# A change to a kernel

A Trainium2 kernel in raw Bass. Each change is traced through the code before it is run; then its result is given, and at the end why.

## The inputs

From the reference program:

~~~python
D_MODEL = 1024
BATCH = 1
SEQ = 512
DEPTH = 1
RMS_EPS = 1e-6
HG_HEADS = 4
HG_DK = 128
HG_DV = 128
HG_WIDTH = 512
HG_CHUNK = 64
RW_HEADS = 8
RW_HEAD = 64
RW_WIDTH = 512
RW_DECAY_LORA = 64
RW_AAA_LORA = 64
RW_GATE_LORA = 128
RW_GN_EPS = 64e-5
RW_COLS = 1792
IN_WIDTHS = (512, 512, 512, 512, 1792, 1024, 1024)
IN_COLS = 5888
PK_HEADS = 8
PK_DIM = 128
PK_HALF = 64
N_KEYS = 128
N_EXPERTS = 16384
PK_TOPK = 16
PEER_BLOCK = 128
PLE_DIM = 256
kernel_name = "hgrn2_rwkv7_peer_hybrid_block"
_drawn_inputs = setup_inputs
def setup_inputs(seed: int = 0) -> dict:
    key = jax.random.key(seed)
    ks = jax.random.split(key, 32)
    f32 = jnp.float32
    def nrm(k, shape, scale):
        return jax.random.normal(k, shape, f32) * scale
    def gain(k, shape):
        return 1.0 + 0.02 * jax.random.normal(k, shape, f32)
    return {
        "x": nrm(ks[0], (BATCH, SEQ, D_MODEL), 1.0),
        "p": nrm(ks[1], (DEPTH, BATCH, SEQ, PLE_DIM), 1.0),
        "norm_mix_w": gain(ks[2], (DEPTH, D_MODEL)),
        "w_in": nrm(ks[3], (DEPTH, D_MODEL, IN_COLS), D_MODEL ** -0.5),
        "hg_lb": nrm(ks[4], (DEPTH + 1, HG_WIDTH), 0.1),
        "hg_norm_w": gain(ks[5], (DEPTH, HG_WIDTH)),
        "rw_mu": jax.random.uniform(ks[6], (DEPTH, RW_COLS), f32),
        "rw_w0": jax.random.uniform(ks[7], (DEPTH, RW_WIDTH), f32, minval=-5.5, maxval=-0.5),
        "rw_w2": nrm(ks[8], (DEPTH, RW_DECAY_LORA, RW_WIDTH), 0.1),
        "rw_a0": nrm(ks[9], (DEPTH, RW_WIDTH), 0.1),
        "rw_a2": nrm(ks[10], (DEPTH, RW_AAA_LORA, RW_WIDTH), 0.1),
        "rw_g2": nrm(ks[11], (DEPTH, RW_GATE_LORA, RW_WIDTH), RW_GATE_LORA ** -0.5),
        "rw_k_k": 0.85 + nrm(ks[12], (DEPTH, RW_WIDTH), 0.02),
        "rw_k_a": gain(ks[13], (DEPTH, RW_WIDTH)),
        "rw_r_k": nrm(ks[14], (DEPTH, RW_WIDTH), 0.1),
        "rw_ln_w": gain(ks[15], (DEPTH, RW_WIDTH)),
        "rw_ln_b": nrm(ks[16], (DEPTH, RW_WIDTH), 0.02),
        "w_branch_hg": nrm(ks[17], (DEPTH, HG_WIDTH, D_MODEL), HG_WIDTH ** -0.5),
        "w_branch_rw": nrm(ks[18], (DEPTH, RW_WIDTH, D_MODEL), RW_WIDTH ** -0.5),
        "w_out": nrm(ks[19], (DEPTH, D_MODEL, D_MODEL), D_MODEL ** -0.5),
        "norm_ffn_w": gain(ks[20], (DEPTH, D_MODEL)),
        "peer_wq": nrm(ks[21], (DEPTH, D_MODEL, PK_HEADS * PK_DIM), D_MODEL ** -0.5),
        "peer_keys": nrm(ks[22], (DEPTH, 2, N_KEYS, PK_HALF), PK_HALF ** -0.5),
        "peer_u": nrm(ks[23], (DEPTH, N_EXPERTS, D_MODEL), D_MODEL ** -0.5),
        "peer_v": nrm(ks[24], (DEPTH, N_EXPERTS, D_MODEL), PK_HEADS ** -0.5),
        "norm_ple_w": gain(ks[25], (DEPTH, D_MODEL)),
        "ple_proj": nrm(ks[26], (DEPTH, PLE_DIM, D_MODEL), PLE_DIM ** -0.5),
        "ple_gate": nrm(ks[27], (DEPTH, D_MODEL, D_MODEL), D_MODEL ** -0.5),
        "final_norm_w": gain(ks[28], (D_MODEL,)),
    }
def setup_inputs(seed=0):
    import zlib
    import numpy as np
    out = dict(_drawn_inputs(seed))
    spreads = {}
    factors = {'hg_lb': 5.641,
     'hg_norm_w': 43.839,
     'rw_w2': 2.951,
     'rw_a0': 2.946,
     'rw_k_k': 126.347,
     'rw_k_a': 4.35,
     'rw_ln_w': 50.81,
     'rw_ln_b': 54.07,
     'norm_ple_w': 200.0,
     'final_norm_w': 20.478,
     'norm_ffn_w': 16.422}
    for name, (base, spread) in spreads.items():
        noise = np.random.default_rng([zlib.crc32(name.encode()), seed]).standard_normal(out[name].shape)
        drawn = base * np.exp(spread * noise) if base else spread * noise
        out[name] = __import__('jax').numpy.asarray(drawn.astype(out[name].dtype))
    for name, factor in factors.items():
        out[name] = (out[name] * factor).astype(out[name].dtype)
    return out
~~~

## The kernel

This version passes the check below. Parts that the changes do not touch are left out, as marked.

~~~python
from contextlib import ExitStack
import concourse.bass as bass
from concourse import mybir
F32 = mybir.dt.float32
I32 = mybir.dt.int32
U32 = mybir.dt.uint32
ALU = mybir.AluOpType
ACT = mybir.ActivationFunctionType
AX = mybir.AxisListType
P = 128
SEQ = 512
D = 1024
KD = D // P
NB = SEQ // P
EPS = 1e-6
GN_EPS = 64e-5
HG_HEADS = 4
RW_HEADS = 8
PAIRS = RW_HEADS // 2
RH = 64
LEVELS = [64, 32, 16, 8, 4, 2, 1]
STRIP = 256
RING = 3
PK_HEADS = 8
N_KEYS = 128
TOPK = 16
PLE = 256
CAND = [TOPK // (i + 1) for i in range(TOPK)]
N_CAND = sum(CAND)
EXP_HALF = 0.6065306597126334
# ... lines 31 to 36 stand in the diff
for _name, _n in [("norm_mix", 8), ("mu", 14), ("w0", 4), ("a0", 4), ("k_k", 4), ("k_a", 4), ("r_k", 4),
                  ("ln_w", 4), ("ln_b", 4), ("lb0", 4), ("lb1", 4), ("hg_norm", 4), ("norm_ple", 8)]:
    COLS[_name] = (_at, _n)
    _at += _n
N_COLS = _at
RW_STRIPS = [14, 10, 11, 8, 9, 12, 13]
FEATURE_STRIPS = RW_STRIPS + [0, 1, 2, 3, 6, 7]
TOKEN_STRIPS = [4, 5]
GATE_STRIPS = list(range(15, 23))
class Link:
    def __init__(self, eng, sem):
        self.eng, self.sem, self.n = eng, sem, 0
    def __call__(self, ins):
        ins.then_inc(self.sem, 1)
        self.n += 1
        self.eng.wait_ge(self.sem, self.n)
    def restart(self):
        self.eng.sem_clear(self.sem)
        self.n = 0
class Core:
    def __init__(self, nc, ctx):
        self.nc, self.phase_sems = nc, []
        self.const = ctx.enter_context(nc.sbuf_tensor("const", [P, 3072], F32))
        self.arena = ctx.enter_context(nc.sbuf_tensor("arena", [P, 97 * SLOT], F32))
        self.bank = [ctx.enter_context(nc.psum_tensor(f"bank{i}", [P, 512], F32)) for i in range(8)]
        at = 0
        def const(n):
            nonlocal at
            at += n
            return self.const[:, at - n:at]
        self.ident = const(P)
        self.ones_pair = const(P)
        self.ones_full = const(P)
        self.mask_t = const(len(LEVELS) * P).rearrange("p (l t) -> p l t", t=P)
        self.mask_n = const(len(LEVELS) * P).rearrange("p (l t) -> p l t", t=P)
        self.causal = const(2 * P).rearrange("p (a t) -> p a t", a=2)
        self.masks = self.const[:, 0:at]
        self.cols = const(N_COLS)
        self.lb = const(4)
        self.one_minus_lb = const(4)
        self.one_minus_ka = const(4)
        self.iota_cand = const(N_CAND)
        self.stats = const(64)
        self.zero_col = const(1)
    def sem(self, name):
        self.phase_sems.append(self.nc.alloc_semaphore(name=name))
        return self.phase_sems[-1]
    def end_phase(self):
# ... lines 85 to 99 left out
def make_constants(core, gp, made):
# ... lines 101 to 107 left out
    did(gp.affine_select(out=core.ident, in_=core.ident, pattern=[[-1, P]], compare_op=ALU.not_equal, fill=1.0,
# ... lines 109 to 119 left out
        for mask, half, lo in ((core.mask_t, 1, 0), (core.mask_n, 0, n_)):
# ... lines 121 to 126 left out
    did(gp.iota(core.iota_cand, pattern=[[1, N_CAND]], base=0, channel_multiplier=0,
                allow_small_or_imprecise_dtypes=True))
    assert n == N_CONSTANTS
def project(core, x, w_in_strips, params, w2, a2, g2):
    nc = core.nc
    m = mixer_inputs(core)
    bank = core.bank
# ... lines 134 to 186 left out
    with nc.Block() as block:
# ... lines 188 to 202 left out
        def _(pe):
# ... lines 204 to 206 left out
            for dk in range(KD):
                for b in range(NB):
                    if dk >= 2 and b == 0:
                        pe.wait_ge(h_ready, dk - 1)
                    ins = pe.transpose(bank[6 + dk % 2][:, b * P:(b + 1) * P], xs[:, b, dk * P:(dk + 1) * P], core.ident)
                ins.then_inc(turned, 1)
            pe.wait_ge(h_ready, KD)
            def strips(i, count):
                for s in range(count):
                    pe.wait_ge(strip_loaded[s], 16 * (i + 1))
                    for half in range(2):
                        tile = 2 * s + half
                        if not (isinstance(i, int) and i == 0):
# ... lines 220 to 256 left out
        def _(act):
# ... lines 258 to 264 left out
            for b in (0, 2):
                act.activation(xs[:, b, :], x_in[:, b, :], ACT.Copy, scale=rstd[:, b:b + 1]).then_inc(scaled_a, 1)
            act.wait_ge(loaded_p, 48)
            for dk in range(KD):
                act.wait_ge(turned, dk + 1)
                act.activation(m["h_t"][:, dk, :], bank[6 + dk % 2][:], ACT.Copy,
# ... lines 271 to 274 left out
            def take_rw(t):
# ... lines 276 to 278 left out
                act.activation(raw[t % 2][:, 1:SEQ + 1], bank[t % 6][:], ACT.Copy).then_inc(cols_taken, 1)
# ... lines 280 to 305 left out
            for j in range(12):
# ... lines 307 to 313 left out
                if not 4 <= j < 8:
                    dest = m["hq"][:, j, :] if j < 4 else m["hgo"][:, j - 8, :]
                    ins = act.activation(dest, bank[t % 6][:], ACT.Copy)
# ... lines 317 to 319 left out
            for t in range(n_feature, n_feature + 2 * NB):
                act.wait_ge(cols_ready, t + 1)
                s, b = divmod(t - n_feature, NB)
                act.activation(m["vh"][:, b, s * STRIP:(s + 1) * STRIP], bank[t % 6][:, 0:STRIP],
                               ACT.Copy).then_inc(cols_taken, 1)
        @block.vector
        def _(v):
# ... lines 327 to 337 left out
            v.tensor_scalar(mean, ssq, 1.0 / D, EPS, ALU.mult, ALU.add).then_inc(ms_ready, 1)
# ... lines 339 to 352 left out
            link(v.tensor_tensor(top, lb_t[:, 2, :], lb_t[:, 3, :], ALU.add))
            link(v.reciprocal(lb_t[:, 0, :], top))
            link(v.tensor_tensor(core.lb, lb_t[:, 2, :], lb_t[:, 0, :], ALU.mult))
            v.tensor_scalar(core.one_minus_lb, core.lb, -1.0, 1.0, ALU.mult, ALU.add)
            at, n = COLS["k_a"]
            link(v.tensor_scalar(core.one_minus_ka, core.cols[:, at:at + n], -1.0, 1.0, ALU.mult, ALU.add))
            def mix_shift(t):
# ... lines 360 to 362 left out
                v.scalar_tensor_tensor(out=dest, in0=diff[:, 0, :], scalar=core.col("mu", c),
                                       in1=raw[t % 2][:, 1:SEQ + 1], op0=ALU.mult, op1=ALU.add).then_inc(mixed, 1)
# ... lines 365 to 372 left out
            for j in range(PAIRS):
# ... lines 374 to 376 left out
                v.tensor_tensor_scan(m["cum"][:, j, :], chunk_ones, m["ld"][:, j, :], 0.0, ALU.mult, ALU.add)
            def finish_kk(j):
                a, k, kk = m["nb"][:, j, :], m["k"][:, j, :], m["kk"][:, j, :]
                v.wait_ge(lora_taken, 2 * j + 2)
                link(v.tensor_scalar(ka[:, 0, :], a, core.col("k_a", j), core.one_minus_ka[:, j:j + 1], ALU.mult, ALU.add))
# ... lines 382 to 391 left out
            for j in range(12):
# ... lines 393 to 399 left out
                elif j < 8:
                    h = j - 4
                    v.tensor_scalar(m["hcum"][:, h, :], sig[:, j % 2, :], core.one_minus_lb[:, h:h + 1],
                                    core.lb[:, h:h + 1], ALU.mult, ALU.add).then_inc(hg_used, 1)
                    v.wait_ge(hg_used, j + 1)
                    v.tensor_scalar(m["hk"][:, h, :], m["hcum"][:, h, :], -1.0, 1.0, ALU.mult,
                                    ALU.add).then_inc(f_ready, 1)
# ... lines 407 to 411 left out
            for h in range(HG_HEADS):
                ins = v.tensor_tensor_scan(m["hcum"][:, h, :], chunk_ones, ln_f[:, h, :], 0.0, ALU.mult, ALU.add)
            link(ins)
def mix(core):
    nc = core.nc
    m = mixer_inputs(core)
    bank = core.bank
# ... lines 419 to 461 left out
    with nc.Block() as block:
# ... lines 463 to 468 left out
        def _(act):
            act.wait_ge(first_state, 1)
            act.nop().then_inc(act_end, 1)
            with act.Fori(0, NB) as c:
# ... lines 473 to 476 left out
                act.activation(v_stage, m["v"][:, :, now], ACT.Copy).then_inc(s["staged"], 1)
                act.activation(v_h, m["vh"][:, bass.ds(c, 1), :], ACT.Copy)
                act.activation(k_stage, m["hk"][:, :, now], ACT.Copy).then_inc(s["staged"], 1)
# ... lines 480 to 488 left out
                act.activation(v_tok, heads_of(bank[6]), ACT.Copy).then_inc(s["tok_taken"], 1)
# ... lines 490 to 494 left out
                act.activation(k_tok, heads_of(bank[7]), ACT.Copy).then_inc(s["tok_taken"], 1)
                act.wait_ge(s["tok_ready"], after("tok_ready", c, 3))
                act.activation(b_tok, heads_of(bank[6]), ACT.Copy).then_inc(s["tok_taken"], 1)
                level_exp(2)
                act.wait_ge(s["tok_ready"], after("tok_ready", c, 4))
                act.activation(k_tok_h, heads_of(bank[7]), ACT.Copy).then_inc(s["tok_taken"], 1)
                for b in range(2):
                    act.wait_ge(s["x_first"], after("x_first", c, b + 1))
                    act.activation(x_n[:, 4 * b:4 * b + 4, :], heads_of(bank[head_bank["z"][b]]),
                                   ACT.Copy).then_inc(s["x_first_taken"], 1)
                for i in range(n_inv):
                    for b in range(2):
                        act.wait_ge(inv_y[b], c * n_inv + i + 1)
                        act.activation(y_sb[:, b], heads_of(bank[head_bank["y"][b]]),
                                       ACT.Copy).then_inc(inv_y_taken[b], 1)
# ... lines 510 to 512 left out
                for e in range(2):
                    ins = act.activation(rhs[:, 4 * e:4 * e + 4, :],
                                         bank[(2, 5)[e]][:, 0:PAIRS * RH].rearrange("p (j v) -> p j v", v=RH), ACT.Copy)
                ins.then_inc(s["rhs_taken"], 1)
                act.wait_ge(s["u_ready"], after("u_ready", c, 1))
                act.activation(u, bank[3][:].rearrange("p (h v) -> p h v", v=RH), ACT.Copy).then_inc(s["u_taken"], 1)
                act.wait_ge(s["hg_out"], after("hg_out", c, 1))
                act.activation(m["hq"][:, :, now], heads_of(bank[0]), ACT.Copy)
                act.wait_ge(s["out_ready"], after("out_ready", c, 1))
                act.activation(m["ld"][:, :, now], heads_of(bank[4]), ACT.Copy).then_inc(act_end, 1)
        @block.vector
        def _(v):
            link = Link(v, vector_link)
            v.wait_ge(first_state, 1)
            v.nop().then_inc(dve_end, 1)
            with v.Fori(0, NB) as c:
# ... lines 529 to 570 left out
                for j in range(PAIRS):
# ... lines 572 to 578 left out
                    if j == 0:
                        v.wait_ge(s["hg_scores"], after("hg_scores", c, 1))
                        v.tensor_tensor(att_t, heads_of(bank[0]), core.ident.unsqueeze(1).to_broadcast([P, HG_HEADS, P]),
                                        ALU.mult).then_inc(s["hg_att"], 1)
                    if j % 2 == 1:
# ... lines 584 to 587 left out
                        v.tensor_tensor(x_t[:, heads, :], x_t[:, heads, :],
                                        core.ident.unsqueeze(1).to_broadcast([P, 4, P]), ALU.add).then_inc(s["xt_first"], 1)
# ... lines 590 to 607 left out
                for h in range(HG_HEADS):
                    v.scalar_tensor_tensor(out=state_h[:, h, :], in0=state_h[:, h, :], scalar=e_inter[:, h, P - 1:P],
                                           in1=heads_of(bank[1])[:, h, :], op0=ALU.mult, op1=ALU.add)
                v.wait_ge(s["state_ready"], after("state_ready", c, 1))
                link(v.tensor_tensor(state, state_0, bank[6][:, 0:PAIRS * RH].rearrange("p (j v) -> p j v", v=RH), ALU.add))
# ... lines 613 to 615 left out
        def _(pe):
            pe.wait_ge(first_state, 1)
            pe.nop().then_inc(pe_end, 1)
            with pe.Fori(0, NB) as c:
# ... lines 620 to 623 left out
                def turn(src, to):
                    for j in range(4):
                        ins = pe.transpose(bank[to][:, j * P:(j + 1) * P], src[:, j, :], core.ident)
# ... lines 627 to 658 left out
                for b in range(2):
# ... lines 660 to 662 left out
                    for j in range(4):
                        ins = pe.transpose(bank[head_bank["z"][b]][:, j * P:(j + 1) * P], x_t[:, 4 * b + j, :], core.ident)
# ... lines 665 to 734 left out
                pe.nop().then_inc(pe_end, 1)
def finish(core, x, w_in_strips, g2, w_branch_hg, w_branch_rw, w_out, norm_ffn, wq):
    nc = core.nc
    m = mixer_inputs(core)
    bank = core.bank
# ... lines 740 to 748 left out
    x2 = core.slots(41, 8, D)[:, X2_AT[0], :]
# ... lines 750 to 787 left out
    with nc.Block() as block:
        @block.sync
        def _(sp):
# ... lines 791 to 804 left out
            sp.dma_start(x2, x[0:P, :]).then_inc(x_loaded, 16)
# ... lines 806 to 808 left out
        def _(pe):
# ... lines 810 to 853 left out
            for half in range(2):
                for k in range(4):
                    dk = 4 * half + k
                    ins = pe.transpose(bank[6 + half][:, k * P:(k + 1) * P], h_tok[:, dk * P:(dk + 1) * P], core.ident)
# ... lines 858 to 871 left out
        def _(act):
            act.wait_ge(g2_loaded, 16)
            act.nop().then_inc(gates_taken, 4)
            with act.Fori(0, PAIRS) as j:
                one = bass.ds(j, 1)
                act.wait_ge(y_done, j + 1)
                act.activation(g2_now, g2_all[:, bass.ds(j * P, P)], ACT.Copy).then_inc(g2_staged, 1)
# ... lines 879 to 893 left out
            act.activation(junk, x2, ACT.Square, accum_out=ssq).then_inc(squares, 1)
            act.wait_ge(ms_ready, 1)
            act.activation(root, mean, ACT.Sqrt).then_inc(x2_rooted, 1)
            for half in range(2):
                act.wait_ge(turned, half + 1)
                act.activation(h_t[:, 4 * half:4 * half + 4, :], bank[6 + half][:].rearrange("p (k t) -> p k t", t=P),
                               ACT.Copy).then_inc(turned_taken, 1)
            for h in range(PK_HEADS):
                act.wait_ge(q_ready, h + 1)
                act.activation(q_t[:, h, :], bank[h % 2][:, 0:P], ACT.Copy).then_inc(turned_taken, 1)
        @block.vector
        def _(v):
            link = Link(v, v_link)
            v.nop().then_inc(y_done, 1)
            with v.Fori(0, PAIRS) as j:
# ... lines 909 to 916 left out
                v.scalar_tensor_tensor(out=yc, in0=bank[4][:], scalar=-1.0 / RH, in1=y, op0=ALU.mult,
                                       op1=ALU.add).then_inc(centred, 1)
                v.wait_ge(o_sum, j + 1)
                v.tensor_scalar(o_root, bank[7][:], 1.0 / P, EPS, ALU.mult, ALU.add).then_inc(rooting, 1)
# ... lines 921 to 923 left out
                v.tensor_scalar(y_root, bank[4][:], 1.0 / RH, GN_EPS, ALU.mult, ALU.add).then_inc(rooting, 1)
# ... lines 925 to 927 left out
                link(v.tensor_scalar(out, yc, col("ln_w"), col("ln_b"), ALU.mult, ALU.add))
                link(v.tensor_tensor(out, out, rk, ALU.add))
# ... lines 930 to 937 left out
            for t in range(KD):
# ... lines 939 to 943 left out
                v.tensor_tensor(merged[:, t, :], gates_0[:, t, :], gates_0[:, KD + t, :], ALU.add).then_inc(merged_ready, 1)
            v.wait_ge(x_loaded, 16)
            for half in range(2):
                v.wait_ge(out_ready, half + 1)
                part = x2[:, half * 512:(half + 1) * 512]
                v.tensor_tensor(part, part, bank[4 + half][:], ALU.add).then_inc(x2_ready, 1)
            v.wait_ge(squares, 1)
            v.tensor_scalar(mean, ssq, 1.0 / D, EPS, ALU.mult, ALU.add).then_inc(ms_ready, 1)
# ... lines 952 to 954 left out
            v.scalar_tensor_tensor(out=h_tok, in0=x2, scalar=rstd, in1=norm_row, op0=ALU.mult,
                                   op1=ALU.mult).then_inc(h_ready, 1)
def experts(core, x, w_out, wq, keys_t, u_emb, v_emb, ple_gate, ple_proj, p_in, final_norm, out):
    nc = core.nc
    bank = core.bank
    m = mixer_inputs(core)
    turns = NB * PK_HEADS // 2
    per_block = PK_HEADS // 2
    picks = 2 * TOPK
    depth = 8
    diags = 4
    uses = picks // depth
    x2, h_tok, q_t = core.slots(41, 8, D), core.slots(33, 8, D), core.slots(49, 8)
    u_ring, v_ring = core.slots(0, 16, D), core.slots(57, 16, D)
# ... lines 969 to 972 left out
    diag = core.slots(31, 1, P)
    onehot = core.arena[:, 91 * SLOT:91 * SLOT + picks * N_CAND]
# ... lines 975 to 997 left out
        ap = core.arena[:, at:at + n]
        at += n
        if dt != F32:
            ap = ap.bitcast(dt)
        return ap if len(shape) == 1 else ap.rearrange("p (a b) -> p a b", b=shape[1])
    top, top_i, top_f = small(4, TOPK), small(4, TOPK, dt=U32), small(4, TOPK)
    cand, cand_id, cand_rest = small(2, N_CAND), small(2, N_CAND), small(2, N_CAND)
    best, best_i, best_f = small(2, TOPK), small(2, TOPK, dt=U32), small(2, TOPK)
    ids_f, shifted, weight = small(picks), small(2, TOPK), small(2, TOPK)
    total, inverse = small(2), small(2)
    gate_next, gate_now = small(2, TOPK), small(2, TOPK)
    ids = small(2, picks, dt=U32)
    dots, gelu, coef = small(2, TOPK), small(2, TOPK), small(2, TOPK)
    assert at <= 31 * SLOT
    keys_zero = core.sem("keys_zeroed")
    keys_loaded = core.sem("keys_loaded")
    ple_loaded = core.sem("ple_weights_loaded")
    u_loaded = [core.sem(f"u_row_loaded{i}") for i in range(depth)]
    v_loaded = [core.sem(f"v_row_loaded{i}") for i in range(depth)]
    u_used = core.sem("u_row_used")
    v_used = core.sem("v_row_used")
    q_staged = core.sem("query_staged")
    sc_ready = core.sem("key_scores_ready")
    sc_taken = core.sem("key_scores_taken")
    ids_ready = core.sem("ids_ready")
    shift_ready = core.sem("best_scores_shifted")
    exp_ready = core.sem("best_scores_exp")
    gelu_ready = core.sem("gelu_ready")
    coef_ready = core.sem("coefficients_ready")
    diag_ready = core.sem("diagonal_ready")
    acc_taken = core.sem("sum_taken")
    v_link = core.sem("experts_vector_link")
    carrier = core.sem("experts_gpsimd_wait_carrier")
    carrier_v = core.sem("experts_vector_wait_carrier")
    carrier_a = core.sem("experts_scalar_wait_carrier")
    branch_ready = core.sem("others_branch_ready")
    branch_used = core.sem("others_branch_used")
    merged_ready = core.sem("others_merged_ready")
    w_out_loaded = [core.sem(f"others_w_out_loaded{i}") for i in range(4)]
    wq_loaded = [core.sem(f"others_wq_loaded{i}") for i in range(4)]
    x_loaded = core.sem("others_x_loaded")
    out_ready = core.sem("others_w_out_summed")
    x2_ready = core.sem("others_x2_ready")
    squares = core.sem("others_squares_summed")
    ms_ready = core.sem("others_mean_squares_ready")
    rooted = core.sem("others_rooted")
    h_ready = core.sem("others_input_ready")
    turned = core.sem("others_input_turned")
# ... lines 1046 to 1051 stand in the diff
    end_ms = core.sem("end_mean_square_ready")
    end_rooted = core.sem("end_rooted")
    end_rstd_ready = core.sem("end_rstd_ready")
    end_turned = core.sem("end_inputs_turned")
    end_turned_taken = core.sem("end_inputs_turned_taken")
    end_gate = core.sem("end_gate_summed")
    end_proj = core.sem("end_proj_summed")
    end_gated = core.sem("end_gated")
# ... lines 1060 to 1065 stand in the diff
        return {5: (0, 1), 6: (2, 3, 4), 7: (5, 6, 7)}.get(q, ())
    with nc.Block() as block:
        @block.sync
        def _(sp):
            sp.wait_ge(keys_zero, 1)
            for c in range(2):
                sp.dma_start(keys[RH * c:RH * (c + 1), c * N_KEYS:(c + 1) * N_KEYS], keys_t[c]).then_inc(keys_loaded, 16)
            for i in range(4):
                sp.wait_ge(branch_ready, 4 * (i + 1))
                sp.dma_start(piece[i], w_out.rearrange("(k p) n -> p k n", p=P)[:, :, i * STRIP:(i + 1) * STRIP],
                             ).then_inc(w_out_loaded[i], 16)
            sp.wait_ge(merged_ready, KD)
            sp.dma_start(x_others, x[P:, :].rearrange("(b p) d -> p b d", p=P)).then_inc(x_loaded, 16)
            for i in range(4):
                sp.wait_ge(out_ready, 3 * (i + 1))
                sp.dma_start(piece[i], wq.rearrange("(k p) n -> p k n", p=P)[:, :, i * STRIP:(i + 1) * STRIP],
                             ).then_inc(wq_loaded[i], 16)
            sp.wait_ge(q_ready, PK_HEADS)
            sp.dma_start(ple_gate_sb, ple_gate.rearrange("(k p) n -> p k n", p=P)).then_inc(ple_loaded, 16)
            sp.dma_start(ple_proj_sb, ple_proj.rearrange("(k p) n -> p k n", p=P)).then_inc(ple_loaded, 16)
            sp.dma_start(p_sb, p_in.rearrange("(b p) d -> p b d", p=P)).then_inc(ple_loaded, 16)
            sp.dma_start(final_row, final_norm.partition_broadcast(P)).then_inc(ple_loaded, 16)
            for b in range(NB):
                sp.wait_ge(end_y, b + 1)
                sp.dma_start(out[b * P:(b + 1) * P, :], y_all[:, b, :]).then_inc(stored, 16)
            sp.wait_ge(stored, 16 * NB)
        @block.gpsimd
        def _(gp):
            gp.memset(keys, 0.0).then_inc(keys_zero, 1)
            def gather(n, parity, half):
                for table, ring, loaded, used in ((u_emb, u_ring, u_loaded, u_used), (v_emb, v_ring, v_loaded, v_used)):
                    for k in range(half * TOPK, (half + 1) * TOPK):
                        gp.wait_ge(used, picks * n + k + 1)
                        gp.sem_inc(carrier, 1)
                        gp.indirect_dma_start(ring[:, k % depth, :], None, table,
                                              bass.IndirectOffsetOnAxis(ap=ids[:, parity, k:k + 1], axis=0),
                                              ).then_inc(loaded[k % depth], 16)
            with gp.Fori(0, turns, 2) as n:
                for parity in range(2):
                    gp.wait_ge(ids_ready, n + parity + 1)
                    gp.sem_inc(carrier, 1)
                    gather(n + parity, parity, 0)
                    gather(n + parity, parity, 1)
        @block.tensor
        def _(pe):
            pe.nop().then_inc(v_used, depth)
            pe.wait_ge(keys_loaded, 32)
            def key_scores(n):
# ... lines 1114 to 1139 left out
            def turn_input(i):
# ... lines 1141 to 1145 left out
                for k in range(4):
                    dk = 4 * (i % 2) + k
                    ins = pe.transpose(bank[3 + i % 2][:, k * P:(k + 1) * P], h_tok[:, 1 + i // 2, dk * P:(dk + 1) * P],
                                       core.ident)
                ins.then_inc(turned, 1)
            def queries(h):
                if h == 0:
                    pe.wait_ge(turned_taken, 6)
                if h >= 2:
                    pe.wait_ge(q_taken, h - 1)
                if h % 2 == 0:
                    pe.wait_ge(wq_loaded[h // 2], 16)
                for k in range(KD):
                    ins = pe.matmul(bank[5 + h % 2][:, 0:SEQ - P], piece[h // 2][:, k, (h % 2) * P:(h % 2 + 1) * P],
                                    h_t[:, k, others], start=(k == 0), stop=(k == KD - 1))
                ins.then_inc(q_ready, 1)
            def rest_of_finish(q):
                if q < 2:
                    for t in range(4 * q, 4 * q + 4):
                        branches(t)
                for i in out_parts(q):
                    output(i)
                if q == 5:
                    for i in range(6):
                        turn_input(i)
                for h in query_heads(q):
                    queries(h)
            def end_inputs(b):
                pe.wait_ge(end_staged, b + 1)
                pe.wait_ge(end_free, b + 1)
                for k in range(2):
                    ins = pe.transpose(bank[7][:, k * P:(k + 1) * P], p_now[:, k * P:(k + 1) * P], core.ident)
                ins.then_inc(end_turned, 1)
                for half in range(2):
                    for k in range(4):
                        dk = 4 * half + k
                        ins = pe.transpose(bank[3 + half][:, k * P:(k + 1) * P], x_now[:, dk * P:(dk + 1) * P], core.ident)
                    ins.then_inc(end_turned, 1)
                pe.wait_ge(ple_loaded, 64)
                for half in range(2):
                    for k in range(KD):
                        if half == 0 and k % 4 == 0:
                            pe.wait_ge(end_turned_taken, 3 * b + 2 + k // 4)
                        ins = pe.matmul(bank[5 + half][:], x_t[:, k, :], ple_gate_sb[:, k, half * 512:(half + 1) * 512],
                                        start=(k == 0), stop=(k == KD - 1))
                    ins.then_inc(end_gate, 1)
            def end_projection(b):
                pe.wait_ge(end_turned_taken, 3 * b + 3)
                for half in range(2):
                    for k in range(2):
                        ins = pe.matmul(bank[(7, 3)[half]][:], p_t[:, k, :], ple_proj_sb[:, k, half * 512:(half + 1) * 512],
                                        start=(k == 0), stop=(k == 1))
                    ins.then_inc(end_proj, 1)
            def turn(n, more, ends=None):
# ... lines 1200 to 1205 stand in the diff
                    if ends is not None and k == 0:
                        end_inputs(ends)
                    if ends is not None and k == TOPK:
# ... lines 1209 to 1220 stand in the diff
            def block_turns(g, last):
                for i in range(per_block):
                    turn(per_block * g + i, not (last and i == per_block - 1), g - 1 if i == 1 else None)
            with pe.Fori(1, NB - 1) as g:
                block_turns(g, False)
            block_turns(NB - 1, True)
            end_inputs(NB - 1)
            end_projection(NB - 1)
        @block.scalar
        def _(act):
            def stage_query(n):
                act.wait_ge(sc_ready, n)
                block_, pair = n // per_block, n % per_block
                act.activation(q_now, q_t[:, bass.ds(2 * pair, 2), bass.ds(block_ * P, P)], ACT.Copy).then_inc(q_staged, 1)
            def head(n, half):
                act.wait_ge(u_used, depth + picks * n + TOPK * (half + 1))
# ... lines 1237 to 1244 stand in the diff
                act.activation(weight, shifted, ACT.Exp).then_inc(exp_ready, 1)
            def root_rest():
                act.wait_ge(ms_ready, 1)
                act.activation(root, mean, ACT.Sqrt).then_inc(rooted, 1)
            def rest_of_finish(q):
                if q == 5:
                    for i in range(6):
                        act.wait_ge(turned, i + 1)
                        b = 1 + i // 2
                        act.activation(h_t[:, 4 * (i % 2):4 * (i % 2) + 4, b * P:(b + 1) * P],
                                       bank[3 + i % 2][:].rearrange("p (k t) -> p k t", t=P), ACT.Copy).then_inc(turned_taken, 1)
                for h in query_heads(q):
                    act.wait_ge(q_ready, h + 1)
                    act.activation(q_t[:, h, others], bank[5 + h % 2][:, 0:SEQ - P], ACT.Copy).then_inc(q_taken, 1)
            stage_query(0)
            softmax_exp(0)
            for n in range(per_block):
                if n == per_block - 1:
                    act.wait_ge(q_taken, 2)
                stage_query(n + 1)
                rest_of_finish(2 * n)
                head(n, 0)
                if 2 * n == 4:
                    root_rest()
                softmax_exp(n + 1)
                rest_of_finish(2 * n + 1)
                head(n, 1)
            act.wait_ge(q_taken, PK_HEADS)
            def end_inputs(b):
                act.wait_ge(ple_loaded, 64)
                act.wait_ge(acc_taken, per_block * (b + 1))
                act.wait_ge(end_free, b + 1)
                act.sem_inc(carrier_a, 1)
                x_b = x2[:, bass.ds((b + X2_AT[0]) % NB, 1), :]
                act.activation(p_now, p_sb[:, bass.ds(b, 1), :], ACT.Copy)
                act.activation(x_now, x_b, ACT.Copy).then_inc(end_staged, 1)
                act.activation(y_all[:, bass.ds(b, 1), :], x_b, ACT.Square, accum_out=end_ssq).then_inc(end_squared, 1)
                act.wait_ge(end_turned, 3 * b + 1)
                act.activation(p_t, bank[7][:, 0:2 * P].rearrange("p (k t) -> p k t", t=P), ACT.Copy).then_inc(end_turned_taken, 1)
                for half in range(2):
                    act.wait_ge(end_turned, 3 * b + 2 + half)
                    for k in range(4):
                        dk = 4 * half + k
                        ins = act.activation(x_t[:, dk, :], bank[3 + half][:, k * P:(k + 1) * P], ACT.Copy,
                                             scale=core.col("norm_ple", dk))
                    ins.then_inc(end_turned_taken, 1)
                act.wait_ge(end_ms, 2 * b + 1)
                act.activation(end_root, end_mean, ACT.Sqrt).then_inc(end_rooted, 1)
# ... lines 1293 to 1298 left out
            def end_norm(b):
# ... lines 1300 to 1302 left out
                act.activation(y_all[:, bass.ds(b, 1), :], x2[:, bass.ds((b + X2_AT[0]) % NB, 1), :], ACT.Square,
# ... lines 1304 to 1306 left out
            def block_turns(g, last):
                for i in range(per_block):
                    n = per_block * g + i
                    more = not (last and i == per_block - 1)
# ... lines 1311 to 1329 left out
        def _(v):
            link = Link(v, v_link)
            v.nop().then_inc(u_used, depth)
            v.nop().then_inc(end_free, 1)
            def select(n):
# ... lines 1335 to 1355 left out
                for i in range(8):
                    w = CAND[i]
                    v.tensor_tensor(cand[:, :, to:to + w], scores_[:, :, 0, i:i + 1].to_broadcast([P, 2, w]),
                                    scores_[:, :, 1, 0:w], ALU.add)
                    v.scalar_tensor_tensor(out=cand_id[:, :, to:to + w], in0=index_[:, :, 0, i:i + 1].to_broadcast([P, 2, w]),
                                           scalar=float(N_KEYS), in1=index_[:, :, 1, 0:w], op0=ALU.mult, op1=ALU.add)
                    to += w
                v.tensor_tensor(cand[:, :, to:], scores_[:, :, 0, 8:16], scores_[:, :, 1, 0:1].to_broadcast([P, 2, 8]), ALU.add)
                link(v.scalar_tensor_tensor(out=cand_id[:, :, to:], in0=index_[:, :, 0, 8:16], scalar=float(N_KEYS),
                                            in1=index_[:, :, 1, 0:1].to_broadcast([P, 2, 8]), op0=ALU.mult, op1=ALU.add))
# ... lines 1366 to 1378 left out
                v.tensor_tensor(shifted, best, best[:, :, 0:1].to_broadcast([P, 2, TOPK]), ALU.subtract).then_inc(shift_ready, 1)
                link(v.tensor_copy(best_f, best_i))
                hot = onehot.rearrange("p (k c) -> p k c", c=N_CAND)
                link(v.tensor_tensor(hot, best_f.rearrange("p h k -> p (h k)").unsqueeze(2).to_broadcast([P, picks, N_CAND]),
                                     core.iota_cand.unsqueeze(1).to_broadcast([P, picks, N_CAND]), ALU.is_equal))
                hot4 = onehot.rearrange("p (h k c) -> p h k c", h=2, c=N_CAND)
                link(v.tensor_tensor(hot4, hot4, cand_id.unsqueeze(2).to_broadcast([P, 2, TOPK, N_CAND]), ALU.mult))
                link(v.tensor_reduce(ids_f, hot, AX.X, ALU.add))
                v.tensor_copy(ids[:, bass.ds(n % 2, 1), :], ids_f).then_inc(ids_ready, 1)
            def softmax_rest(n):
                v.wait_ge(exp_ready, n + 1)
                link(v.tensor_reduce(total, weight, AX.X, ALU.add))
                link(v.reciprocal(inverse, total))
                link(v.tensor_tensor(gate_next, weight, inverse.unsqueeze(2).to_broadcast([P, 2, TOPK]), ALU.mult))
            def merge(t):
# ... lines 1394 to 1398 left out
                v.tensor_tensor(merged[:, t, :], gates[:, t, :], gates[:, KD + t, :], ALU.add).then_inc(merged_ready, 1)
            def residual(i):
# ... lines 1401 to 1404 left out
                v.tensor_tensor(part, part, bank[3 + i % 4][:, 0:STRIP], ALU.add).then_inc(x2_ready, 1)
            def mean_squares():
# ... lines 1407 to 1411 left out
                v.tensor_scalar(mean, mean, 1.0 / D, EPS, ALU.mult, ALU.add).then_inc(ms_ready, 1)
# ... lines 1413 to 1424 left out
            def take_sum(n):
                for half in range(2):
                    v.wait_ge(v_used, depth + picks * (n + 1))
                    at = (n // per_block + X2_AT[0]) % NB
                    part = x2[:, bass.ds(at, 1), half * 512:(half + 1) * 512]
                    ins = v.tensor_tensor(part, part, bank[half][:], ALU.add)
                ins.then_inc(acc_taken, 1)
                v.wait_ge(acc_taken, n + 1)
                v.sem_inc(carrier_v, 1)
            def end_mean_square(b, i):
                v.wait_ge(end_squared, 2 * b + i + 1)
                v.tensor_scalar((end_mean, mean_3)[i], (end_ssq, ssq_3)[i], 1.0 / D, EPS, ALU.mult, ALU.add).then_inc(end_ms, 1)
            def end_reciprocal(b, i):
                v.wait_ge(end_rooted, 2 * b + i + 1)
                v.reciprocal((end_rstd, rstd_3)[i], (end_root, root_3)[i]).then_inc(end_rstd_ready, 1)
            def end_x_half(b, half):
                cols = slice(half * 512, (half + 1) * 512)
                v.wait_ge(end_gated, 2 * b + half + 1)
                v.wait_ge(end_proj, 2 * b + half + 1)
                link(v.tensor_tensor(x_now[:, cols], x_now[:, cols], bank[(7, 3)[half]][:], ALU.mult))
                x_b = x2[:, bass.ds((b + X2_AT[0]) % NB, 1), cols]
                v.tensor_tensor(x_b, x_b, x_now[:, cols], ALU.add).then_inc(end_x, 1)
            def end_output(b):
                v.wait_ge(end_rstd_ready, 2 * b + 2)
                v.scalar_tensor_tensor(out=y_all[:, bass.ds(b, 1), :], in0=x2[:, bass.ds((b + X2_AT[0]) % NB, 1), :],
                                       scalar=rstd_3, in1=final_row, op0=ALU.mult, op1=ALU.mult).then_inc(end_y, 1)
            def end_step(b, q, k):
                if (q, k) == (2, 5):
                    end_mean_square(b, 0)
                if (q, k) == (2, 11):
                    end_reciprocal(b, 0)
                if q == 3 and k in (11, 13):
                    end_x_half(b, (k - 11) // 2)
                if (q, k) == (3, 15):
                    v.wait_ge(end_x, 2 * b + 2)
                    v.sem_inc(end_free, 1)
                if (q, k) == (4, 5):
                    end_mean_square(b, 1)
                if (q, k) == (4, 11):
                    end_reciprocal(b, 1)
                if (q, k) == (4, 13):
                    end_output(b)
            def dot_products(n, half, i=None, b=None):
                h = h_tok[:, bass.ds(n // per_block, 1), :]
                for k in range(half * TOPK, (half + 1) * TOPK):
                    v.wait_ge(u_loaded[k % depth], 16 * (uses * n + k // depth + 1))
                    row = u_ring[:, k % depth, :]
                    v.scalar_tensor_tensor(out=row, in0=row, scalar=1.0, in1=h, op0=ALU.mult, op1=ALU.mult,
                                           accum_out=dots[:, half, k % TOPK:k % TOPK + 1]).then_inc(u_used, 1)
                    if isinstance(n, int) and n < per_block:
                        rest_of_finish(2 * n + half, k % TOPK)
                    if k == 9 and not (isinstance(n, int) and n == 0):
                        take_sum(n - 1)
                    if i in (1, 2):
                        end_step(b, 2 * i + half, k % TOPK)
# ... lines 1480 to 1485 stand in the diff
                link(v.tensor_copy(gate_now, gate_next))
                dot_products(n, 0, i, b)
                coefficients(n, 0)
                norms = isinstance(n, int) and n == 2
                if norms:
                    mean_squares()
                if more:
# ... lines 1493 to 1502 stand in the diff
            link.restart()
            for n in range(per_block):
                turn(n, True)
            def block_turns(g, last):
                for i in range(per_block):
                    turn(per_block * g + i, not (last and i == per_block - 1), i, g - 1)
            with v.Fori(1, NB - 1) as g:
                block_turns(g, False)
            block_turns(NB - 1, True)
            take_sum(turns - 1)
            b = NB - 1
            end_mean_square(b, 0)
            end_reciprocal(b, 0)
            end_x_half(b, 0)
            end_x_half(b, 1)
            end_mean_square(b, 1)
            end_reciprocal(b, 1)
            end_output(b)
def hybrid_block(nc, x, strips, params, w2, a2, g2, w_branch_hg, w_branch_rw, w_out, norm_ffn, wq, keys_t, u_emb, v_emb,
                 ple_gate, ple_proj, p_in, final_norm, out):
    with ExitStack() as ctx:
        core = Core(nc, ctx)
        project(core, x, strips, params, w2, a2, g2)
        core.end_phase()
        mix(core)
        finish(core, x, strips, g2, w_branch_hg, w_branch_rw, w_out, norm_ffn, wq)
        experts(core, x, w_out, wq, keys_t, u_emb, v_emb, ple_gate, ple_proj, p_in, final_norm, out)
def kernel(**inputs):
    import numpy as np
    import concourse.bacc as bacc
    from concourse.bass_utils import run_bass_kernel_spmd
    a = {name: np.asarray(value) for name, value in inputs.items()}
    vectors = [a["norm_mix_w"], a["rw_mu"], a["rw_w0"], a["rw_a0"], a["rw_k_k"], a["rw_k_a"], a["rw_r_k"], a["rw_ln_w"],
               a["rw_ln_b"], a["hg_lb"][0], a["hg_lb"][1], a["hg_norm_w"], a["norm_ple_w"]]
    arrays = {
        "x": a["x"][0],
        "w_in_strips": a["w_in"][0].reshape(KD, P, -1, STRIP).transpose(2, 1, 0, 3),
        "params": np.concatenate([vector.reshape(-1, P).T for vector in vectors], axis=1),
        "w2": a["rw_w2"][0], "a2": a["rw_a2"][0], "g2": a["rw_g2"][0],
        "w_branch_hg": a["w_branch_hg"][0], "w_branch_rw": a["w_branch_rw"][0], "w_out": a["w_out"][0],
        "norm_ffn": a["norm_ffn_w"][0], "wq": a["peer_wq"][0], "keys_t": a["peer_keys"][0].transpose(0, 2, 1),
        "u_emb": a["peer_u"][0], "v_emb": a["peer_v"][0], "ple_gate": a["ple_gate"][0], "ple_proj": a["ple_proj"][0],
        "p_in": a["p"][0, 0], "final_norm": a["final_norm_w"],
    }
    arrays = {name: np.ascontiguousarray(value) for name, value in arrays.items()}
    nc = bacc.Bacc("TRN2", target_bir_lowering=False, num_devices=1)
    args = [nc.dram_tensor(name, value.shape, mybir.dt.from_np(value.dtype), kind="ExternalInput").ap()
# ... lines 1550 to 1554 left out
~~~

## The check

Each version is built for the chip and then run in the instruction-level simulator with its race detector on. The run must end, and the outputs must be finite and agree with the reference within bounds. A version can fail by a data race, a semaphore race, a deadlock, NaN or inf, wrong values, a read of memory that it has not written, or a refusal by the build. The simulator fills memory that was never written with NaN and refuses most reads of bytes that still belong to an earlier tile. The race detector takes semaphore waits and drains, with what follows from them, as order. Queue order serves between TensorE's matmuls and transposes, except in the row-tile case below; on another engine it does not order a compute instruction's write after an earlier compute instruction's read, whatever the distance. It also counts as data races, when nothing orders them, two engines on one PSUM bank and 32-partition quadrant, reads included; two matmuls from different row tiles of one tiling mode into one bank and quadrant; and two Pool instructions in which different Q7 cores both read or both write the same 16 partitions, the cores being counted from each operand's start partition. A wait on an engine's compute instruction covers its earlier compute instructions. Most reads of SBUF or PSUM bytes last written under another tensor's name are refused, padding included.

## Change 1, to the kernel above

~~~diff
--- before.py
+++ after.py
@@ -31,6 +31,7 @@
 LOWEST = -3.0e38
 N_CONSTANTS = 9 + 6 * len(LEVELS)
 SLOT = 512
+VECTOR_ROWS = [8, 10, 12, 14, 16, 18, 20, 22, 24, 26, 28, 30]
 X2_AT = [3, 0, 1, 2]
 COLS = {}
 _at = 0
@@ -1046,6 +1047,7 @@
     turned_taken = core.sem("others_input_turned_taken")
     q_ready = core.sem("others_queries_ready")
     q_taken = core.sem("others_queries_taken")
+    v_added = core.sem("v_row_added_by_vector")
     end_free = core.sem("end_buffers_free")
     end_staged = core.sem("end_inputs_staged")
     end_squared = core.sem("end_squares_summed")
@@ -1060,6 +1062,17 @@
     end_x = core.sem("end_x_ready")
     end_y = core.sem("end_output_ready")
     stored = core.sem("end_output_stored")
+    def vector_sums(n, k):
+        return isinstance(n, int) and n < per_block and k in VECTOR_ROWS
+    def tensor_rows(n):
+        return [k for k in range(picks) if not vector_sums(n, k)]
+    def diagonal(n, k):
+        return tensor_rows(n).index(k)
+    def diagonals_before(n):
+        few = picks - len(VECTOR_ROWS)
+        return few * n if isinstance(n, int) and n < per_block else picks * n - (picks - few) * per_block
+    def vector_count(n, k):
+        return len(VECTOR_ROWS) * n + sum(row <= k for row in VECTOR_ROWS)
     def out_parts(q):
         return {2: range(0, 5), 3: range(5, 10), 4: range(10, 12)}.get(q, ())
     def query_heads(q):
@@ -1200,6 +1213,7 @@
                 if more:
                     key_scores(n + 1)
                 first_block = isinstance(n, int) and n < per_block
+                last_row = tensor_rows(n)[-1]
                 for k in range(picks):
                     if first_block and k % TOPK == 0:
                         rest_of_finish(2 * n + k // TOPK)
@@ -1209,12 +1223,19 @@
                         end_projection(ends)
                     if k == 0 and not (isinstance(n, int) and n == 0):
                         pe.wait_ge(acc_taken, n)
+                    if vector_sums(n, k):
+                        continue
                     pe.wait_ge(v_loaded[k % depth], 16 * (uses * n + k // depth + 1))
-                    pe.wait_ge(diag_ready, picks * n + k + 1)
+                    pe.wait_ge(diag_ready, diagonals_before(n) + diagonal(n, k) + 1)
+                    if vector_sums(n, k - 1):
+                        pe.wait_ge(v_added, vector_count(n, k - 1))
                     for half in range(2):
-                        ins = pe.matmul(bank[half][:], diag[:, k % diags, :], v_ring[:, k % depth, half * 512:(half + 1) * 512],
-                                        start=(k == 0), stop=(k == picks - 1))
-                    ins.then_inc(v_used, 1)
+                        ins = pe.matmul(bank[half][:], diag[:, diagonal(n, k) % diags, :], v_ring[:, k % depth, half * 512:(half + 1) * 512],
+                                        start=(k == 0), stop=(k == last_row))
+                    if vector_sums(n, k - 1):
+                        ins.then_inc(v_used, 2)
+                    else:
+                        ins.then_inc(v_used, 1)
             key_scores(0)
             for n in range(per_block):
                 turn(n, True)
@@ -1237,8 +1258,14 @@
                 act.activation(gelu[:, half, :], dots[:, half, :], ACT.Gelu).then_inc(gelu_ready, 1)
                 act.wait_ge(coef_ready, 2 * n + half + 1)
                 for k in range(TOPK * half, TOPK * (half + 1)):
-                    act.wait_ge(v_used, depth + picks * n + k - diags + 1)
-                    act.activation(diag[:, k % diags, :], core.ident, ACT.Copy,
+                    if vector_sums(n, k):
+                        continue
+                    d = diagonal(n, k)
+                    if d >= diags:
+                        act.wait_ge(v_used, depth + picks * n + tensor_rows(n)[d - diags] + 1)
+                    elif not (isinstance(n, int) and n == 0):
+                        act.wait_ge(v_used, depth + picks * (n - 1) + tensor_rows(n - 1)[d - diags] + 1)
+                    act.activation(diag[:, d % diags, :], core.ident, ACT.Copy,
                                    scale=coef[:, half, k % TOPK:k % TOPK + 1]).then_inc(diag_ready, 1)
             def softmax_exp(n):
                 act.wait_ge(shift_ready, n + 1)
@@ -1480,6 +1507,17 @@
             def coefficients(n, half):
                 v.wait_ge(gelu_ready, 2 * n + half + 1)
                 v.tensor_tensor(coef[:, half, :], gelu[:, half, :], gate_now[:, half, :], ALU.mult).then_inc(coef_ready, 1)
+            def add_rows(n, half):
+                if not any(vector_sums(n, k) for k in range(TOPK * half, TOPK * (half + 1))):
+                    return
+                v.wait_ge(coef_ready, 2 * n + half + 1)
+                for k in range(TOPK * half, TOPK * (half + 1)):
+                    if vector_sums(n, k):
+                        v.wait_ge(v_loaded[k % depth], 16 * (uses * n + k // depth + 1))
+                        x_b = x2[:, X2_AT[0], :]
+                        v.scalar_tensor_tensor(out=x_b, in0=v_ring[:, k % depth, :], scalar=coef[:, half, k % TOPK:k % TOPK + 1],
+                                               in1=x_b, op0=ALU.mult, op1=ALU.add).then_inc(v_added, 1)
+                        v.wait_ge(v_added, vector_count(n, k))
             def turn(n, more, i=None, b=None):
                 if not (isinstance(n, int) and n == 0):
                     v.wait_ge(coef_ready, 2 * n)
@@ -1493,10 +1531,12 @@
                     select(n + 1)
                 if norms:
                     normed()
+                add_rows(n, 0)
                 dot_products(n, 1, i, b)
                 coefficients(n, 1)
                 if more:
                     softmax_rest(n + 1)
+                add_rows(n, 1)
                 link.restart()
             select(0)
             softmax_rest(0)
~~~

### Trace

1. The hunks, in order.
- `VECTOR_ROWS`: the twelve even rows 8 to 30.
- New semaphore `v_added`.
- Helpers `vector_sums`, `tensor_rows`, `diagonal`, `diagonals_before`, `vector_count`.
- PE `turn`: `last_row`.
- PE `turn`: skips vector rows, recounts `diag_ready`, waits on `v_added`, indexes `diag` by `diagonal`, increments `v_used` by 2 or 1; banks 0 and 1.
- ACT `head`: skips vector rows, new `v_used` waits for the four `diag` slots.
- DVE `add_rows`: reads `v_ring` and `coef`, updates `x2[:, 3, :]`, increments and waits on `v_added`.
- DVE `turn`: calls `add_rows(n, 0)` and `add_rows(n, 1)`.

2. Constants. picks = 32, depth = 8, diags = 4, uses = 4, per_block = 4. For n = 0..3 the tensor rows are 0..7, 9, 11, ..., 31, twenty in all, so few = 20 and last_row = 31. `diagonals_before` gives 0, 20, 40, 60, and for n = 4 gives 128 − 48 = 80, which continues the count. ACT increments `diag_ready` once per tensor row, so PE's wait matches. Inside `Fori`, n is not an int, all 32 rows are tensor rows, and for n = 12..15 `n < per_block` is false. `start` stays on k = 0 and `stop` on k = 31.

3. Does `v_used` keep its total? Rows 0..7 add 8 and the twelve odd rows add 24, which is 32 a turn. After `pe.nop().then_inc(v_used, depth)` the value in turn n runs 8+32n+1 up to 8+32n+8, then +10, +12, up to +32. `take_sum` waits for `depth + picks * (n + 1)`, which is reached exactly at row 31. At k = 0, `vector_sums(n, -1)` is false. The build question is the increment of 2: the Trainium skill's page "Trainium Kernel Development and Optimization" lists compute semaphores as moving by 1, yet `pe.nop().then_inc(v_used, depth)` already adds 8 from this queue. What the builder does with 2 on a matmul is not printed.

4. Which values do the gather's waits ask for? `gp.wait_ge(used, picks * n + k + 1)` runs for every k, unchanged. In turn 0, k = 0..15 asks 1..16. The semaphore goes 0, 8, 9, ..., 16. Values 1..7 are passed by the first jump in the passing version too, and that jump is one increment from one instruction. For k = 16 the wait is 17; the semaphore steps 16 to 18 on row 9's matmul. All increments come from PE in program order, so one fixed instruction meets the wait of 17: row 9's second matmul. That matmul follows `pe.wait_ge(v_added, vector_count(n, 8))` = 1, so DVE's read of slot 0 is finished before row 16 overwrites slot 0. For k = 17 the wait is 18, the same matmul, which frees slot 1. For turn 1, k = 6 asks 39, met at 40 by row 31, which waited for `v_added` ≥ 12, row 30's read of slot 6. Ring reuse is ordered.

5. ACT's `diag` waits. For d = 4..7 the wait is 8+32n+row+1 for rows 0..3. Row 9 has d = 8 and waits for row 4 (13). Row 17 has d = 12 and waits for `tensor_rows[8]` = 9, value 18, exact. For n = 1, d = 0: `tensor_rows(0)[-4]` = 25, value 8+26 = 34; row 25 had d = 16, slot 0, the slot now written. At n = 4 inside `Fori(1, ...)`, `tensor_rows(n - 1)` is evaluated on a non-int and gives all rows, so d = 0..3 waits on rows 28..31: values 8+96+29 = 133, 134, 135, 136. Slot 0 was last read by row 25 (130), slot 1 by row 27 (132), slot 2 by 29 (134), slot 3 by 31 (136). Each wait is at or above the need; 133 and 135 are met by the jumps to 134 and 136. Slot numbering restarts at 0 each turn since 20 and 32 divide by 4.

6. Can the new waits form a cycle? The gather order per turn is u0..15, v0..15, u16..31, v16..31. `add_rows(n, 0)` needs v8..v14. The gather of v8 waits for PE row 0, which needs diag 0, which needs `coefficients(n, 0)`, issued earlier on DVE. PE rows 0..7 need `acc_taken` ≥ n, from `take_sum(n - 1)` at k = 9 of the first dot products, also earlier. PE's `rest_of_finish(2n)` at k = 0 depends on DVE work; in the passing version `dot_products(n, 1)` already needed u16, queued behind v15, which waits for PE row 7. So everything PE does up to row 7 can only depend on DVE work before `dot_products(n, 1)`, and `add_rows(n, 0)` needs at most PE row 6. Row 9 waits for DVE's row 8, which comes.

7. `add_rows(n, 1)`. Row 16 needs v16, gathered after PE row 9. Row 24 needs v24, wait 25, met at 26 by PE row 17, which needs `v_added` for row 16, diag 12 and `rest_of_finish(2n + 1)` at k = 16. That call sits before `continue`, so it still runs. Its DVE inputs could lie in later DVE code only if they came before k = 9 of `dot_products(n + 1, 0)`, where `take_sum` waits for row 31; more tightly, u rows of turn n+1 are gathered behind v31, which waits for PE row 23, so no dot product of turn n+1 can precede PE's k = 16. ACT's `head(n, 1)` precedes `stage_query(n + 2)` and follows `softmax_exp(n + 1)`, fed by the earlier `select`. Row 30 needs PE row 23, which needs DVE row 22. The chain alternates forward without a loop.

8. Ordering on `x2[:, 3, :]`. Each add is followed by `v.wait_ge(v_added, vector_count(n, k))`: 1..4, then 5..12, then 13 onward, exact. The earlier writer `take_sum(n - 1)` waits for `acc_taken` ≥ n after its writes. The last add of turn n is waited on before `take_sum(n)`. For n = 0 the writer is `finish`, a previous block, under the same `arena` tensor. ACT's `end_inputs(0)` waits for `acc_taken` ≥ 4, from `take_sum(3)`, after all adds. The block-0 `h_tok` was made in `finish`. The `x2` slices in `residual` and `mean_squares` are left out.

9. `coef`. DVE reads it after `v.wait_ge(coef_ready, 2 * n + half + 1)`. The next write, `coefficients(n + 1, half)`, comes after the `v_added` wait on the last read. Values: coef times row added into x2 equals the diagonal matmul's term, only summed in another order; at = (0 + 3) % 4 = 3 matches `X2_AT[0]`.

10. Operands and neighbours. All three SBUF inputs start at partition 0, shapes [128, 1024] and [128, 1], fp32. `link.restart()` clears `v_link` after `add_rows(n, 1)`, whose waits only add distance after the last `link`. One more semaphore and no new space.

11. Weighing. No count disagrees, no cycle appears, and each new access has a wait. The riskiest is DVE's read of a `v_ring` slot that the gather then overwrites, closed by `pe.wait_ge(v_added, vector_count(n, k - 1))` ahead of the matmul that adds 2. The residual doubt is the odd waits (17, 133) met by a jump of 2, but a single ordered instruction meets each. The version should pass.

Verdict before the run: it passes the check (chance of passing: 77 in 100).

### Result

The version passed the check.

## Why change 1 passed

A near version failed with a semaphore race:

~~~text
SemaphoreRace: PE (I-3567) increments semaphore 195:v_row_used from 17 to 18 and is not ordered after Activation (I-5774)'s wait for it >= 14, which can be met by PE (I-3553) (incremented it to 14) and also by this update: on hardware the wait may pass after either.
~~~

From that version to this one:

~~~diff
--- before.py
+++ after.py
@@ -32,5 +32,5 @@
 N_CONSTANTS = 9 + 6 * len(LEVELS)
 SLOT = 512
-VECTOR_ROWS = [9, 11, 13, 15, 17, 19, 21, 23, 25, 27, 29, 31]
+VECTOR_ROWS = [8, 10, 12, 14, 16, 18, 20, 22, 24, 26, 28, 30]
 X2_AT = [3, 0, 1, 2]
 COLS = {}
@@ -1225,13 +1225,16 @@
                         pe.wait_ge(acc_taken, n)
                     if vector_sums(n, k):
-                        pe.wait_ge(v_added, vector_count(n, k))
-                        pe.nop().then_inc(v_used, 1)
                         continue
                     pe.wait_ge(v_loaded[k % depth], 16 * (uses * n + k // depth + 1))
                     pe.wait_ge(diag_ready, diagonals_before(n) + diagonal(n, k) + 1)
+                    if vector_sums(n, k - 1):
+                        pe.wait_ge(v_added, vector_count(n, k - 1))
                     for half in range(2):
                         ins = pe.matmul(bank[half][:], diag[:, diagonal(n, k) % diags, :], v_ring[:, k % depth, half * 512:(half + 1) * 512],
                                         start=(k == 0), stop=(k == last_row))
-                    ins.then_inc(v_used, 1)
+                    if vector_sums(n, k - 1):
+                        ins.then_inc(v_used, 2)
+                    else:
+                        ins.then_inc(v_used, 1)
             key_scores(0)
             for n in range(per_block):
~~~

The weakest place is the release of a `v_ring` slot that only VectorE reads. The near version released it with `pe.nop().then_inc(v_used, 1)`. Its rows 0..8 take `v_used` from 8 to 17, so the step 17 to 18 in the message (I-3567) is likely row 9's nop. The increment to 14 (I-3553) is likely row 5's matmul, and ACT waits for 14 before rewriting that `diag` slot.

The rule comes from the Trainium skill's page "PSUM — Partial Sum Buffer": a nop runs on the sequencer, which waits for earlier instructions to be dispatched, not completed. The nop waited on `v_added`, and VectorE's row 9 needs only gather k = 9, which needs row 1's slot. It can therefore fire while earlier matmuls are in flight, and ACT may overwrite a diagonal still being read. The message agrees with the page.

This version drops that nop. The next tensor row waits `pe.wait_ge(v_added, vector_count(n, k - 1))` and its matmul carries `ins.then_inc(v_used, 2)`. Matmuls complete in program order, so each wait has one meeting instruction. The odd rows could not all stay: each vector row now needs a tensor row right after it, which row 31 lacks. The seeding `pe.nop().then_inc(v_used, depth)` remains and is harmless because no matmul of that block precedes it. The increment of 2 on a chip: not run.

The trace in hindsight. Step 4 decided it: row 9's matmul, after the `v_added` wait, alone meets the waits for 17 and 18. Its ground, "from PE in program order", holds because each in-loop increment sits on a matmul; the near version's nop also came from PE and raced.

Step 6 is right in "`add_rows(n, 0)` needs at most PE row 6". Gathers are issued in order, so v14 follows v9 to v13, whose waits need rows 1 to 5, and its own wait of 32n+15 needs row 6.

The result settles the doubts on the increment of 2 and on waits 17, 133 and 135, in the simulator only. Steps 6 to 8 rested on left-out lines (`rest_of_finish`, `residual`, `mean_squares`).

To carry over. When rows move off TensorE but its semaphore still counts slot releases, check that every increment that follows matmuls sits on a matmul, or is otherwise ordered after their increments or after the waits that counted them, which a nop alone is not, and that the matmul carrying the extra count first waits for the other engine's read.
